# A change to a kernel

A Trainium2 kernel in Tile. Each change is traced through the code before it is run; then its result is given, and at the end why.

## The inputs

From the reference program:

~~~python
D_MODEL = 2048
BATCH = 1
SEQ = 256
DEPTH = 2
N_EVEN = (DEPTH + 1) // 2
N_ODD = DEPTH // 2
NORM_EPS = 1e-6
NEG_INF = -1e30
FORCE_SCORE = 1e30
TINY = 1e-30
D_A = D_MODEL
A_DK = 128
A_HEADS = D_A // 128
A_DV = D_A // A_HEADS
A_QK = A_HEADS * A_DK
A_CHUNK = 64
D_B = D_MODEL
B_HEADS = 16
B_DH = D_B // B_HEADS
B_KV = 4
B_HPG = B_HEADS // B_KV
B_KVW = B_KV * B_DH
CMP_LEN = 32
CMP_STRIDE = 16
SEL_LEN = 64
SEL_TOPK = 16
WIN = 512
WIN_QB = 128
SEL_QB = 32
D_RNN = 2560
RG_BLOCKS = 10
RG_BS = D_RNN // RG_BLOCKS
CONV_W = 4
RG_C = 8.0
EVEN_SIZES = (A_QK, A_QK, D_A, D_A, D_B, B_KVW, B_KVW, B_KVW, B_KVW, B_KVW, B_KVW, 3 * B_HEADS, D_B)
EVEN_IN = sum(EVEN_SIZES)
EVEN_SPLIT_AT = tuple(int(v) for v in np.cumsum(EVEN_SIZES)[:-1])
EVEN_MIX = D_A + D_B
kernel_name = "hybrid_hgrn2_nsa_rglru_trunk"
_first_inputs = setup_inputs
_narrow_inputs = setup_inputs
~~~

The reference program's inputs, by name, type and shape:

~~~text
x: float32 [1, 256, 2048]
norm_w: float32 [2, 2048]
final_norm_w: float32 [2048]
even_w_in: float32 [1, 2048, 15408]
even_w_out: float32 [1, 4096, 2048]
hgrn_lb_logits: float32 [1, 2048]
hgrn_norm_w: float32 [1, 2048]
cmp_pe_k: float32 [1, 32, 128]
cmp_w1_k: float32 [1, 4096, 128]
cmp_w2_k: float32 [1, 128, 128]
cmp_pe_v: float32 [1, 32, 128]
cmp_w1_v: float32 [1, 4096, 128]
cmp_w2_v: float32 [1, 128, 128]
odd_w_in: float32 [1, 2048, 5120]
odd_w_out: float32 [1, 2560, 2048]
rg_conv_w: float32 [1, 4, 2560]
rg_conv_b: float32 [1, 2560]
rg_w_a: float32 [1, 10, 256, 256]
rg_b_a: float32 [1, 2560]
rg_w_i: float32 [1, 10, 256, 256]
rg_b_i: float32 [1, 2560]
rg_lambda: float32 [1, 2560]
~~~

## The kernel

This version passes the check below.

~~~python
from contextlib import ExitStack, nullcontext
import numpy as np
import concourse.bass as bass
import concourse.tile as tile
from concourse import mybir
from concourse._compat import with_exitstack
F32 = mybir.dt.float32
F32R = mybir.dt.float32r
U8 = mybir.dt.uint8
AF = mybir.ActivationFunctionType
ALU = mybir.AluOpType
AX = mybir.AxisListType
PSUM = bass.MemoryType.PSUM
P = 128
T = 256
D = 2048
KT = D // P
UC = 256
KC = 4
EPS = 1e-6
WARM = 4
NEG = -1e30
TINY = 1e-30
HEADS = 16
SLOPES = [2.0 ** (-8.0 * (i + 1) / HEADS) for i in range(HEADS)]
SCALE = 128 ** -0.5
RNT = 20
AHEAD = 600
V_NW0, V_NW1, V_FW, V_LB, V_GAIN = 0, 16, 32, 48, 64
V_CW, V_CB, V_BA, V_BI, V_LAM = 80, 160, 180, 200, 220
V_PEK, V_PEV = 240, 272
NV = 304
C_ID, C_D0, C_D1, C_ROW, C_HEAD, NCONST = 0, 128, 400, 928, 929, 931
def shape_constants():
    c = np.zeros((P, NCONST), np.float32)
    i = np.arange(P)
    c[:, C_ID:C_ID + P] = np.eye(P)
    def follows(w, d):
        n = 4 if d else 2
        t = i[(i // w) % n >= max(d, 1)]
        return ((i[:, None] // (n * w) == t[None, :] // (n * w)) & (i[:, None] // w == t[None, :] // w - max(d, 1)))
    m = np.zeros((P, 4, 192), np.float32)
    m[:, 0, :64] = follows(1, 0)
    for r, w in ((1, 2), (2, 8)):
        m[:, r] = np.concatenate([follows(w, d) for d in (1, 2, 3)], axis=1)
    m[:, 3, :64] = follows(32, 0)
    ends = np.arange(16) * 16 + 31
    def dist(t, s):
        d = (t[:, None] - s[None, :]).astype(np.float32)
        return np.where(d >= 0, -d, np.float32(NEG))
    cmp0, cmp1 = dist(i, ends), dist(i + P, ends)
    cmp0[:, 15] = cmp1[:, 15] = NEG
    cmp0[:31] = 0.0
    near, far = dist(i, i), dist(i + P, i)
    c[:, C_D0:C_D0 + 272] = np.concatenate([cmp0, near, near], 1)
    c[:, C_D1:C_D1 + 528] = np.concatenate([cmp1, far, far, near, near], 1)
    c[:, C_ROW] = i >= 31
    for h in range(2):
        c[:, C_HEAD + h] = i // 16 % 2 == h
    return c, m
@with_exitstack
def trunk_kernel(ctx: ExitStack, tc: tile.TileContext, x, vecs, consts, blocks, w_in, w_vg, w_out,
                 w1, w2, o_in, o_gate, o_out, out):
    nc = tc.nc
    V, S, TE = nc.vector, nc.scalar, nc.tensor
    ctx.enter_context(tc.manual_schedule(engines={mybir.EngineType.PE}))
    cst = ctx.enter_context(tc.tile_pool(name="cst", bufs=1))
    raw = ctx.enter_context(tc.tile_pool(name="raw", bufs=4))
    spl = ctx.enter_context(tc.tile_pool(name="spl", bufs=3))
    acc = ctx.enter_context(tc.tile_pool(name="acc", bufs=2, space=PSUM))
    sd = ctx.enter_context(tc.tile_pool(name="sd", bufs=4, space=PSUM))
    def bank():
        return sd.tile([P, 512], F32, name="sb")
    vec = cst.tile([P, NV], F32, name="vec")
    con = cst.tile([P, NCONST], F32, name="con")
    w2_sb = cst.tile([P, 2, P], F32, name="w2_sb")
    hx = cst.tile([P, KT, 2, T], F32R, name="hx")
    rB = cst.tile([P, T], F32, name="rB")
    rT = cst.tile([P, 2], F32, name="rT")
    ssum = cst.tile([P, 2, T], F32, name="ssum")
    ones = cst.tile([P, P], F32, name="ones")
    eps = cst.tile([P, 1], F32, name="eps")
    V.memset(ones, 1.0)
    V.memset(eps, EPS)
    ident = con[:, C_ID:C_ID + P]
    def vcol(base, n=1):
        return vec[:, base:base + n]
    beside = []
    def start(chain):
        beside.append([chain, 0])
        advance(beside[-1])
    def advance(entry):
        try:
            entry[1] = next(entry[0])
        except StopIteration:
            beside.remove(entry)
    def tick():
        for entry in list(beside):
            entry[1] -= 1
            if entry[1] <= 0:
                advance(entry)
    def drain():
        while beside:
            tick()
    def split(dst_h, dst_l, src):
        S.copy(dst_h, src)
        V.tensor_tensor(dst_l, src, dst_h, op=ALU.subtract)
    def chunk(src, cols=KC * UC, pool=spl):
        r = raw.tile([P, KC * UC], F32, name="wr")
        nc.sync.dma_start(r[:, :cols] if len(src.shape) == 2 else
                          r[:, :cols].rearrange("p (k c) -> p k c", k=src.shape[1]), src)
        w = pool.tile([P, 2, KC * UC], F32R, name="w")
        with tc.high_priority(offset=AHEAD):
            split(w[:, 0, :cols], w[:, 1, :cols], r[:, :cols])
        return w
    def mm3(o, ah, al, bh, bl, start, stop):
        TE.matmul(o, ah, bh, start=start, stop=False, skip_group_check=True)
        TE.matmul(o, ah, bl, start=False, stop=False, skip_group_check=True)
        TE.matmul(o, al, bh, start=False, stop=stop, skip_group_check=True)
    def mm2(o, a, b, start, stop):
        TE.matmul(o, a[:, 0], b, start=start, stop=False, skip_group_check=True)
        TE.matmul(o[:, 0], a[:, 1], b[:, 0], start=False, stop=stop, skip_group_check=True)
    def unit_chunks(ps, srcs, act, cs, tok=False):
        last = len(srcs) - 1
        for c in cs:
            w = first_chunk.pop() if first_chunk else chunk(srcs[c])
            for n in range(2):
                for k in range(KC):
                    a = act(c * KC + k)
                    ns = slice(n * P, n * P + P)
                    wk = w[:, :, k * UC:(k + 1) * UC]
                    first, final = c == 0 and k == 0 and ps not in begun, c == last and k == KC - 1
                    if tok:
                        mm2(ps[:, n], a[:, :, ns], wk, first, final)
                    else:
                        mm2(ps[:, n], wk[:, :, ns], a, first, final)
            tick()
    def unit(srcs, act, tok=False):
        ps = acc.tile([P, 2, 2, T], F32, name="ps")
        unit_chunks(ps, srcs, act, range(len(srcs)), tok)
        return ps
    def two_units(srcs, act):
        pss = [acc.tile([P, 2, 2, T], F32, name="ps") for _ in srcs]
        n = len(srcs[0])
        for cs in (range(n - 1), (n - 1,)):
            for ps, s in zip(pss, srcs):
                unit_chunks(ps, s, act, cs)
        return pss
    def normed(dst, ps, pool, name="sg"):
        t = pool.tile([P, 2, T], F32, name=name)
        S.copy(t, ps[:, :, 1])
        V.tensor_tensor(dst, ps[:, :, 0], t, op=ALU.add)
        V.tensor_tensor(dst, dst, rB2(), op=ALU.mult)
    def normed_tok(dst, ps, pool, name="sg"):
        t = pool.tile([P, 2, UC], F32, name=name)
        for j in range(2):
            S.activation(t[:, j], ps[:, j, 1], AF.Copy, scale=rT[:, j:j + 1])
            V.scalar_tensor_tensor(dst[:, j], ps[:, j, 0], rT[:, j:j + 1], t[:, j], op0=ALU.mult, op1=ALU.add)
    def scaled_split(k, src, wcol):
        S.activation(hx[:, k, 0], src, AF.Copy, scale=wcol)
        V.scalar_tensor_tensor(hx[:, k, 1], src, wcol, hx[:, k, 0], op0=ALU.mult, op1=ALU.subtract)
    x_in = []
    def x_tile(pieces=1):
        c, n = len(x_in), KC // pieces
        xt = x0.tile([P, KC, T], F32, name="xt", bufs=4)
        x_in.append(xt)
        for i in range(0, KC, n):
            nc.sync.dma_start(xt[:, i:i + n], x[:, c * KC + i:c * KC + i + n])
            with tc.high_priority(offset=AHEAD):
                for j in range(i, i + n):
                    scaled_split(c * KC + j, xt[:, j], vcol(V_NW0 + c * KC + j))
            yield
    def begin(src, pieces):
        r = raw.tile([P, KC * UC], F32, name="wr")
        w = spl.tile([P, 2, KC * UC], F32R, name="w")
        n = KC * UC // pieces
        xs = x_tile(pieces)
        for i in range(pieces):
            cs = slice(i * n, (i + 1) * n)
            nc.sync.dma_start(r[:, cs], src[:, cs])
            with tc.high_priority(offset=AHEAD):
                split(w[:, 0, cs], w[:, 1, cs], r[:, cs])
            next(xs)
        first_chunk.append(w)
    first_chunk, begun = [], []
    def h_act(k):
        if k // KC >= len(x_in):
            next(x_tile())
        return hx[:, k]
    def unit_gate():
        ps = acc.tile([P, 2, 512], F32, name="ps")
        cols = UC + 48
        for k0 in range(0, KT, 3):
            n = min(3, KT - k0)
            w = chunk(w_vg[k0:k0 + n].rearrange("k p c -> p k c"), n * cols)
            for j in range(2):
                for k in range(n):
                    a = h_act(k0 + k)
                    ws = slice(k * cols, (k + 1) * cols)
                    ts = slice(j * P, (j + 1) * P)
                    mm3(ps[:, j, :cols], a[:, 0, ts], a[:, 1, ts], w[:, 0, ws], w[:, 1, ws],
                        k0 + k == 0, k0 + k == KT - 1)
            tick()
        return ps
    def even_unit(u, tok=False):
        u -= u > 46
        srcs = [w_in[u, c] for c in range(KT // KC)]
        return unit(srcs, h_act, tok)
    def rB2(n=2):
        return rB.unsqueeze(1).broadcast_to([P, n, T])
    def rms_scale(also_tokens):
        ps = bank()
        for i in range(1 if also_tokens else 2):
            TE.matmul(ps[:, :T], ones, ssum[:, i], start=(i == 0), stop=(also_tokens or i == 1))
        S.activation(rB, ps[:, :T], AF.Sqrt, bias=eps, scale=1.0 / D)
        V.reciprocal(rB, rB)
        if also_tokens:
            p2 = bank()
            for j in range(2):
                TE.matmul(p2[:, 2 * j:2 * j + 2], ssum[:, 0, j * P:(j + 1) * P], ones[:, 0:2],
                          start=(j == 0), stop=(j == 1), skip_group_check=True)
            S.activation(rT, p2.rearrange("p (a b) -> p a b", b=2)[:, 0:2, 0], AF.Sqrt, bias=eps, scale=1.0 / D)
            V.reciprocal(rT, rT)
    def layer_0_scale():
        part = x0.tile([P, 4, T], F32, name="part")
        for c, xt in enumerate(x_in):
            sq = x0.tile([P, KC, T], F32, name="sq", bufs=2)
            S.activation(sq, xt, AF.Square)
            V.tensor_reduce(part[:, c], sq.rearrange("p k t -> p t k"), axis=AX.X, op=ALU.add)
        V.tensor_tensor(part[:, 0:2], part[:, 0:2], part[:, 2:4], op=ALU.add)
        V.tensor_tensor(ssum[:, 0], part[:, 0], part[:, 1], op=ALU.add)
        yield 2
        rms_scale(True)
    nc.sync.dma_start(vec, vecs)
    tc.swap_default_side()
    yp = tc.alloc_tile_pool(name="yp", bufs=10)
    kv = tc.alloc_tile_pool(name="kv", bufs=1)
    tc.swap_default_side()
    x0 = tc.alloc_tile_pool(name="x0", bufs=1)
    def gated(pool, ps, name="tmp"):
        g = pool.tile([P, 2, T], F32, name=name)
        normed(g, ps, pool)
        s = pool.tile([P, 2, T], F32, name="sg")
        S.activation(s, g, AF.Tanh, scale=0.5)
        V.scalar_tensor_tensor(g, s, 1.0, g, op0=ALU.add, op1=ALU.mult)
        return g
    KH = kv.tile([P, 4, 528], F32R, name="KH")
    KL = kv.tile([P, 4, 528], F32R, name="KL")
    VH = kv.tile([P, 2, 2, 512], F32R, name="VH")
    VL = kv.tile([P, 2, 2, 512], F32R, name="VL")
    CV = kv.tile([96, 4, P], F32R, name="CV")
    gates = kv.tile([P, 2, 48], F32, name="gates")
    begin(w_in[40, 0], 2)
    kc_ps = [acc.tile([P, 2, 2, T], F32, name="ps") for _ in range(2)]
    zeros = cst.tile([P, 512], F32, name="zeros")
    V.memset(zeros, 0.0)
    for n in range(WARM):
        TE.matmul(kc_ps[n // 2][:, n % 2].rearrange("p a t -> p (a t)"), ones, zeros, start=True, stop=True,
                  skip_group_check=True)
    begun.extend(kc_ps)
    for c in range(KT // KC):
        for u in range(2):
            unit_chunks(kc_ps[u], [w_in[40 + u, i] for i in range(KT // KC)], h_act, (c,))
            if (c, u) == (2, 0):
                h_act(12)
        if c == 2:
            start(layer_0_scale())
    drain()
    x0.release()
    tc.swap_default_side()
    cm = tc.alloc_tile_pool(name="cm", bufs=2)
    nc.sync.dma_start(w2_sb, w2)
    kcs = []
    for which, vpe in ((0, V_PEK), (1, V_PEV)):
        kc = cm.tile([P, 66, 16], F32, name="kc")
        V.tensor_copy(kc[:, 64:66], vcol(vpe, 32).rearrange("p (a b) -> p a b", b=16))
        for u in range(2):
            ps = kc_ps[u] if which == 0 else even_unit(42 + u)
            normed(kc[:, 32 * u:32 * u + 32].rearrange("p (g m) b -> p g (m b)", g=2), ps, cm)
        kcs.append(kc)
    nc.sync.dma_start(con, consts)
    masks = cst.tile([P, 4, 192], U8, name="masks")
    lb = cst.tile([P, KT], F32, name="lb")
    lb1 = cst.tile([P, KT], F32, name="lb1")
    mk = cm.tile([P, 4, 192], F32, name="mk", bufs=1)
    nc.sync.dma_start(mk, blocks)
    V.tensor_copy(masks, mk)
    e = cm.tile([P, KT], F32, name="e", bufs=1)
    z = cm.tile([P, KT], F32, name="z", bufs=1)
    V.tensor_tensor(e, vcol(V_LB, 16), vcol(V_LB, 16), op=ALU.subtract)
    S.activation(e, e, AF.Exp)
    V.reciprocal(z, e)
    V.tensor_tensor(e, e, z, op=ALU.mult)
    V.tensor_tensor(lb, e, e, op=ALU.subtract)
    V.tensor_scalar(lb1, lb, -1.0, 1.0, op0=ALU.mult, op1=ALU.add)
    lam = vcol(V_LAM, RNT)
    ab = cm.tile([P, RNT], F32, name="ab", bufs=1)
    ex = cm.tile([P, RNT], F32, name="ex", bufs=1)
    zz = cm.tile([P, RNT], F32, name="zz", bufs=1)
    z2 = cm.tile([P, RNT], F32, name="z2", bufs=1)
    po = cm.tile([P, RNT], F32, name="po", bufs=1)
    cpos = cst.tile([P, RNT], F32, name="cpos")
    cneg = cst.tile([P, RNT], F32, name="cneg")
    V.tensor_scalar(ab, lam, -1.0, None, op0=ALU.mult)
    V.tensor_tensor(ab, ab, lam, op=ALU.max)
    S.activation(ex, ab, AF.Exp, scale=-1.0)
    V.tensor_scalar(z2, ex, 2.0, None, op0=ALU.add)
    V.reciprocal(z2, z2)
    V.tensor_tensor(zz, ex, z2, op=ALU.mult)
    V.tensor_tensor(z2, zz, zz, op=ALU.mult)
    V.memset(po, 1.0 / 19.0)
    for n in range(17, 0, -2):
        V.tensor_tensor(po, po, z2, op=ALU.mult)
        V.tensor_scalar(po, po, 1.0 / n, None, op0=ALU.add)
    V.tensor_tensor(po, po, zz, op=ALU.mult)
    V.tensor_scalar(ab, lam, -1.0, 0.0, op0=ALU.mult, op1=ALU.max)
    V.scalar_tensor_tensor(ab, po, 2.0, ab, op0=ALU.mult, op1=ALU.add)
    V.tensor_scalar(cpos, ab, 8.0, None, op0=ALU.mult)
    V.tensor_scalar(cneg, ab, -8.0, None, op0=ALU.mult)
    def compress(which, kc):
        pc = bank()
        for c in range(4):
            r = cm.tile([P, KC * UC], F32, name="w1", bufs=2)
            nc.sync.dma_start(r, w1[which, c])
            for i in range(8):
                b = 8 * c + i
                TE.matmul(pc[:, 66 * (b // 16):66 * (b // 16) + 66], r[:, i * P:(i + 1) * P], kc[:, :, b % 16],
                          start=(b == 0), stop=(b == 31), skip_group_check=True)
            yield 1
        ts = cm.tile([P, 2, 66], F32, name="cs", bufs=1)
        S.copy(ts, pc[:, :132].rearrange("p (a b) -> p a b", a=2))
        bias = cm.tile([P, 1], F32, name="cb", bufs=1)
        V.tensor_tensor(bias, ts[:, 0, 64:65], ts[:, 1, 65:66], op=ALU.add)
        hp = cm.tile([P, 4, 16], F32, name="hp", bufs=1)
        sg = cm.tile([P, 4, 16], F32, name="hs", bufs=1)
        V.memset(hp, 0.0)
        V.tensor_tensor(hp[:, :, 0:15], ts[:, 0, 0:64].rearrange("p (g m) -> p g m", g=4)[:, :, 0:15],
                        ts[:, 1, 0:64].rearrange("p (g m) -> p g m", g=4)[:, :, 1:16], op=ALU.add)
        V.tensor_scalar(hp[:, :, 0:15], hp[:, :, 0:15], bias, None, op0=ALU.add)
        S.activation(sg, hp, AF.Sigmoid)
        V.tensor_tensor(hp, hp, sg, op=ALU.mult)
        yield 2
        pc = bank()
        if which == 0:
            TE.matmul(pc[:, :64], w2_sb[:, 0], hp.rearrange("p g m -> p (g m)"), start=True, stop=True)
            cv = cm.tile([P, 4, 16], F32, name="cv", bufs=1)
            S.copy(cv, pc[:, :64].rearrange("p (g m) -> p g m", g=4))
            split(KH[:, :, 0:16], KL[:, :, 0:16], cv)
        else:
            hp6 = cm.tile([P, 4, 6, 16], F32, name="hp6", bufs=1)
            V.tensor_copy(hp6, hp.unsqueeze(2).broadcast_to([P, 4, 6, 16]))
            for g in range(4):
                TE.matmul(pc[:96, g * P:g * P + P], hp6[:, g].rearrange("p a m -> p (a m)"), w2_sb[:, 1],
                          start=(g == 0), stop=(g == 3), skip_group_check=True)
            cw = cm.tile([96, 4, P], F32, name="cw", bufs=1)
            S.copy(cw, pc[:96].rearrange("p (g d) -> p g d", g=4))
            S.copy(CV, cw)
            V.tensor_tensor(CV[64:96], cw[64:96], CV[64:96], op=ALU.subtract)
    start(compress(0, kcs[0]))
    for br, u0 in ((0, 44), (1, 48)):
        for u in range(2):
            ps = even_unit(u0 + u)
            t = cm.tile([P, 2, T], F32, name="tmp")
            normed(t, ps, cm)
            tv = t.rearrange("p g (b s) -> p g b s", b=2)
            def dst(k):
                return k[:, 2 * u:2 * u + 2, 16:528].rearrange("p g (b r s) -> p g b r s", b=2, r=2)[:, :, :, br]
            split(dst(KH), dst(KL), tv)
        if br == 0:
            start(compress(1, kcs[1]))
    for br, u0 in ((0, 46), (1, 50)):
        for u in range(2):
            t = cm.tile([P, 2, UC], F32, name="tmp")
            if br == 0 and u == 0:
                ps = unit_gate()
                for j in range(2):
                    S.activation(t[:, j], ps[:, j, :UC], AF.Copy, scale=rT[:, j:j + 1])
                    S.activation(gates[:, j], ps[:, j, UC:UC + 48], AF.Sigmoid, scale=rT[:, j:j + 1])
                V.tensor_scalar(gates, gates, 0.5, None, op0=ALU.mult)
            else:
                normed_tok(t, even_unit(u0 + u, tok=True), cm)
            split(VH[:, br, :, u * UC:(u + 1) * UC], VL[:, br, :, u * UC:(u + 1) * UC], t)
    drain()
    cm.release()
    at = tc.alloc_tile_pool(name="at", bufs=2)
    tc.swap_default_side()
    def attention(p, qh, ql):
        g = p // 2
        probs = []
        pc = at.tile([P, 2, 3, 2, 16], F32, name="pc")
        yield 2 + (p == 7)
        for j in range(2):
            nk = 272 if j == 0 else 528
            dd = con[:, C_D0:C_D0 + 272] if j == 0 else con[:, C_D1:C_D1 + 528]
            pr = at.tile([P, 2, nk], F32, name=f"pr{j}")
            mx = at.tile([P, 2, 3], F32, name="mx")
            zs = at.tile([P, 2, 3], F32, name="zs")
            def branch(h, br):
                return (pr[:, h, 0:16] if br == 0 else
                        pr[:, h, 16:nk].rearrange("p (b r s) -> p b r s", r=2, s=P)[:, :, br - 1])
            for h in range(2):
                qs = slice(j * P, (j + 1) * P)
                c0 = 0
                for wdt in ((272,) if j == 0 else (272, 256)):
                    ps = bank()
                    ks = slice(c0, c0 + wdt)
                    mm3(ps[:, :wdt], qh[:, h, qs], ql[:, h, qs], KH[:, g, ks], KL[:, g, ks], True, True)
                    V.scalar_tensor_tensor(pr[:, h, ks], dd[:, ks], SLOPES[2 * p + h] / SCALE, ps[:, :wdt],
                                           op0=ALU.mult, op1=ALU.add)
                    c0 += wdt
                V.tensor_reduce(mx[:, h, 1:3], pr[:, h, 16:nk].rearrange("p (b r s) -> p r b s", r=2, s=P),
                                axis=AX.XY, op=ALU.max)
                if j == 1 and h == 0:
                    yield 1
            V.tensor_reduce(mx[:, :, 0], pr[:, :, 0:16], axis=AX.X, op=ALU.max)
            V.tensor_scalar(mx, mx, -SCALE, None, op0=ALU.mult)
            for h in range(2):
                for br in range(3):
                    S.activation(branch(h, br), branch(h, br), AF.Exp, bias=mx[:, h, br:br + 1], scale=SCALE,
                                 accum_out=zs[:, h, br:br + 1])
            V.reciprocal(zs, zs)
            V.tensor_tensor(zs, zs, gates[:, j, 6 * p:6 * p + 6].rearrange("p (h b) -> p h b", h=2), op=ALU.mult)
            if j == 0:
                V.tensor_tensor(zs[:, :, 0], zs[:, :, 0],
                                con[:, C_ROW:C_ROW + 1].broadcast_to([P, 2]), op=ALU.mult)
            for h in range(2):
                V.tensor_scalar(pc[:, j, :, h], branch(h, 0).unsqueeze(1).broadcast_to([P, 3, 16]), zs[:, h, 0:1], None,
                                op0=ALU.mult)
                for br in range(1, 3):
                    V.tensor_scalar(branch(h, br), branch(h, br), zs[:, h, br:br + 1], None, op0=ALU.mult)
            probs.append(pr)
            yield 1 + j
        vs = slice(g * P, g * P + P)
        todo = []
        for j, pr in enumerate(probs):
            tiles = [(br, b) for br in range(2) for b in range(j + 1)]
            parts = []
            for b0 in range(0, len(tiles), 2):
                pt = bank()
                for i, (br, b) in enumerate(tiles[b0:b0 + 2]):
                    c0 = 16 + b * 256 + br * P
                    for h in range(2):
                        TE.transpose(pt[:, 256 * i + P * h:256 * i + P * h + P], pr[:, h, c0:c0 + P], ident)
                th = at.tile([P, 512], F32R, name="th")
                tl = at.tile([P, 512], F32R, name="tl")
                split(th, tl, pt)
                for i, (br, b) in enumerate(tiles[b0:b0 + 2]):
                    hs_ = slice(256 * i, 256 * i + 256)
                    parts.append((VH[:, br, b, vs], VL[:, br, b, vs], th[:, hs_], tl[:, hs_]))
            todo.append(parts)
            if j == 1:
                pt = bank()
                for i in range(2):
                    TE.transpose(pt[:96, i * P:i * P + P], pc[:, i].rearrange("p a h m -> p (a h m)"), ident)
                ct = at.tile([96, 2, 2, P], F32R, name="ct")
                for h in range(2):
                    src = pt[:96, 0:T].rearrange("p (j t) -> p j t", j=2)
                    hm = con[:96, C_HEAD + h:C_HEAD + h + 1]
                    S.activation(ct[:, :, h], src, AF.Copy, scale=hm)
                    V.scalar_tensor_tensor(ct[32:64, :, h], src[32:64], hm[32:64], ct[32:64, :, h],
                                           op0=ALU.mult, op1=ALU.subtract)
            yield 3 - j
        po = bank()
        for j, parts in enumerate(todo):
            for n, part in enumerate(parts):
                mm3(po[:, 256 * j:256 * j + 256], *part, j == 0 and n == 0, False)
            if j == 1:
                TE.matmul(po, CV[:, g], ct.rearrange("p j h t -> p (j h t)"), start=False, stop=True,
                          skip_group_check=True)
            yield 1
        y = at.tile([P, 2, T], F32, name="tmp")
        V.tensor_tensor(y.rearrange("p h (j t) -> p j h t", j=2), po.rearrange("p (j h t) -> p j h t", j=2, h=2),
                        sils[p].rearrange("p h (j t) -> p j h t", j=2), op=ALU.mult)
        yB.append(y_parts(y))
    def y_parts(y):
        yx = yp.tile([P, 2, 2, T], F32R, name="yx")
        split(yx[:, :, 0], yx[:, :, 1], y)
        return yx
    def hgrn_products(p):
        return (lambda: even_unit(8 + p)), (lambda: even_unit(p)), (lambda: even_unit(16 + p, tok=True))
    def query(p):
        ps = even_unit(32 + p)
        t = at.tile([P, 2, T], F32, name="tmp")
        normed(t, ps, at)
        qh = at.tile([P, 2, T], F32R, name="qh")
        ql = at.tile([P, 2, T], F32R, name="ql")
        split(qh, ql, t)
        start(attention(p, qh, ql))
    def gate(p):
        sils.append(gated(at, even_unit(52 + p), "sil"))
    yB, yA, sils = [], [], []
    for p in range(7):
        query(p)
        if p < 6:
            gate(p)
    query(7)
    gate(6)
    gate(7)
    first = list(hgrn_products(0))
    first[:2] = [lambda ps=f(): ps for f in first[:2]]
    drain()
    at.release()
    kv.release()
    tc.swap_default_side()
    X1 = tc.alloc_tile_pool(name="X1", bufs=1)
    tc.swap_default_side()
    x1 = X1.tile([P, KT, T], F32, name="x1")
    def y_act(ys):
        return lambda k: ys[k // 2][:, k % 2]
    def out_proj_b():
        for u in range(8):
            us = slice(2 * u, 2 * u + 2)
            xr = hg.tile([P, 2, T], F32, name="tmp")
            nc.sync.dma_start(xr, x[:, us])
            ps = unit([w_out[u, 4 + c] for c in range(4)], y_act(yB))
            V.tensor_tensor(x1[:, us], ps[:, :, 0], xr, op=ALU.add)
            V.tensor_tensor(x1[:, us], ps[:, :, 1], x1[:, us], op=ALU.add)
    hg = tc.alloc_tile_pool(name="hg", bufs=2)
    def hgrn_pair(p, ps_f, ps_q, ps_v):
        ps = ps_f()
        g = hg.tile([P, 2, T], F32, name="tmp")
        normed(g, ps, hg)
        f = hg.tile([P, 4, P], F32, name="f")
        k = hg.tile([P, 4, P], F32, name="k")
        f2 = f.rearrange("p (h j) t -> p h (j t)", h=2)
        k2 = k.rearrange("p (h j) t -> p h (j t)", h=2)
        S.activation(f2, g, AF.Sigmoid)
        S.activation(k2, g, AF.Sigmoid, scale=-1.0)
        for h in range(2):
            c = slice(2 * p + h, 2 * p + h + 1)
            V.tensor_scalar(f2[:, h], f2[:, h], lb1[:, c], lb[:, c], op0=ALU.mult, op1=ALU.add)
            V.tensor_scalar(k2[:, h], k2[:, h], lb1[:, c], None, op0=ALU.mult)
        V.tensor_scalar(f, f, TINY, None, op0=ALU.max)
        ps = ps_q()
        g = hg.tile([P, 2, T], F32, name="tmp")
        normed(g, ps, hg)
        s = hg.tile([P, 2, T], F32, name="sg")
        S.activation(s, g, AF.Sigmoid)
        q = hg.tile([P, 4, 192], F32, name="q")
        V.tensor_tensor(q[:, :, 0:P], g.rearrange("p h (j t) -> p (h j) t", t=P),
                        s.rearrange("p h (j t) -> p (h j) t", t=P), op=ALU.mult)
        v = hg.tile([P, 2, UC], F32, name="v")
        start(hgrn(p, q, f, k, v))
        normed_tok(v, ps_v(), hg)
    def hgrn(p, q, f, k, v):
        def halves(t, w):
            return t.rearrange("p j (n a w) -> p (j n) a w", a=2, w=w)
        qe = q[:, :, 0:P].rearrange("p j (n a) -> p j n a", a=2)
        fe = f.rearrange("p j (n a) -> p j n a", a=2)
        qo = q[:, :, P:192]
        qg = hg.tile([P, 4, P], F32, name="qg")
        kg = hg.tile([P, 4, P], F32, name="kg")
        qge = qg.rearrange("p j (n a) -> p j n a", a=2)
        kge = kg.rearrange("p j (n a) -> p j n a", a=2)
        ke = k.rearrange("p j (n a) -> p j n a", a=2)
        V.tensor_tensor(qo, qe[:, :, :, 1], fe[:, :, :, 1], op=ALU.mult)
        V.tensor_tensor(qge[:, :, :, 0], qe[:, :, :, 0], fe[:, :, :, 0], op=ALU.mult)
        V.tensor_tensor(qge[:, :, :, 1], qo, fe[:, :, :, 0], op=ALU.mult)
        V.tensor_tensor(kge[:, :, :, 0], ke[:, :, :, 0], fe[:, :, :, 1], op=ALU.mult)
        V.tensor_copy(kge[:, :, :, 1], ke[:, :, :, 1])
        gend = hg.tile([P, 4 * 64], F32, name="g2")
        V.tensor_tensor(gend.rearrange("p (j n) -> p j n", j=4), fe[:, :, :, 0], fe[:, :, :, 1], op=ALU.mult)
        att = hg.tile([P, 4, P], F32, name="att")
        yield 3
        odd = att.rearrange("p j (n a) -> p j n a", a=2)[:, :, :, 1]
        for b in range(2):
            ps = bank()
            for i in range(2):
                j = 2 * b + i
                TE.matmul(ps[:, 192 * i:192 * i + 192], k[:, j], q[:, j], start=(i == 0), stop=(i == 1),
                          skip_group_check=True)
            pv = ps[:, :384].rearrange("p (j c) -> p j c", j=2)
            V.tensor_tensor(att[:, 2 * b:2 * b + 2], pv[:, :, 0:P],
                            ident.unsqueeze(1).broadcast_to([P, 2, P]), op=ALU.mult)
            V.copy_predicated(odd[:, 2 * b:2 * b + 2], masks[:, 0, 0:64].unsqueeze(1).broadcast_to([P, 2, 64]),
                              pv[:, :, P:192])
        def grow(w, gend):
            nb = 4 * P // (2 * w)
            gp = gend.rearrange("p (n a) -> p n a", a=2)
            qv, kv_ = halves(qg, w), halves(kg, w)
            V.tensor_tensor(qv[:, :, 1], qv[:, :, 1], gp[:, :, 0:1].broadcast_to([P, nb, w]), op=ALU.mult)
            V.tensor_tensor(kv_[:, :, 0], kv_[:, :, 0], gp[:, :, 1:2].broadcast_to([P, nb, w]), op=ALU.mult)
            if w < 64:
                g2 = hg.tile([P, nb], F32, name=f"g{2 * w}", bufs=1)
                V.tensor_tensor(g2, gp[:, :, 0], gp[:, :, 1], op=ALU.mult)
                return g2
        for m, w in ((1, 2), (2, 8)):
            n = P // (4 * w)
            qx = hg.tile([P, 4, 192], F32, name="qx")
            x1_ = qx[:, :, 0:96].rearrange("p j (n c) -> p j n c", n=n)
            x2_ = qx[:, :, 96:160].rearrange("p j (n c) -> p j n c", n=n)
            x3_ = qx[:, :, 160:192].rearrange("p j (n c) -> p j n c", n=n)
            qv = qg.rearrange("p j (n c) -> p j n c", n=n)
            kv_ = kg.rearrange("p j (n c) -> p j n c", n=n)
            gv = gend.rearrange("p (j n a) -> p j n a", j=4, a=4)
            def q_(b):
                return qv[:, :, :, b * w:b * w + w]
            def k_(b):
                return kv_[:, :, :, b * w:b * w + w]
            def g_(b):
                return gv[:, :, :, b:b + 1].broadcast_to([P, 4, n, w])
            S.copy(x1_, qv[:, :, :, w:])
            V.tensor_tensor(x2_[:, :, :, 0:w], q_(2), g_(1), op=ALU.mult)
            V.tensor_tensor(x2_[:, :, :, w:], q_(3), g_(2), op=ALU.mult)
            V.tensor_tensor(x3_, x2_[:, :, :, w:], g_(1), op=ALU.mult)
            yield 1
            pss = []
            for h in range(2):
                ps = bank()
                for i in range(2):
                    TE.matmul(ps[:P - w, 192 * i:192 * i + 192], kg[:, 2 * h + i, 0:P - w], qx[:, 2 * h + i],
                              start=(i == 0), stop=(i == 1), skip_group_check=True)
                pss.append(ps)
            V.tensor_tensor(q_(1), q_(1), g_(0), op=ALU.mult)
            V.tensor_tensor(q_(2), x2_[:, :, :, 0:w], g_(0), op=ALU.mult)
            V.tensor_tensor(q_(3), x3_, g_(0), op=ALU.mult)
            g2 = hg.tile([P, 3, 4 * n], F32, name=f"g{w}")
            gf = gend.rearrange("p (n a) -> p n a", a=4)
            V.tensor_tensor(g2[:, 0], gf[:, :, 2], gf[:, :, 3], op=ALU.mult)
            V.tensor_tensor(g2[:, 1], gf[:, :, 1], g2[:, 0], op=ALU.mult)
            V.tensor_tensor(g2[:, 2], gf[:, :, 0], g2[:, 1], op=ALU.mult)
            V.tensor_tensor(k_(2), k_(2), g_(3), op=ALU.mult)
            for b in range(2):
                gb = g2[:, 1 - b].rearrange("p (j n) -> p j n", j=4).unsqueeze(3).broadcast_to([P, 4, n, w])
                V.tensor_tensor(k_(b), k_(b), gb, op=ALU.mult)
            gend = g2[:, 2]
            s1 = P - w
            for h in range(2):
                av = att[:s1, 2 * h:2 * h + 2].rearrange("p j (n c) -> p j n c", n=n)
                pv = pss[h][:s1, 0:384].rearrange("p (j c) -> p j c", j=2)
                c0 = 0
                for d in range(1, 4):
                    cols = 32 * (4 - d)
                    V.copy_predicated(av[:, :, :, d * w:],
                                      masks[:s1, m, c0:c0 + cols].rearrange("p (n c) -> p n c", n=n).unsqueeze(1)
                                      .broadcast_to([s1, 2, n, cols // n]),
                                      pv[:, :, c0:c0 + cols].rearrange("p j (n c) -> p j n c", n=n))
                    c0 += cols
            if w == 2:
                yield 1
        yield 1
        ps = bank()
        w = 32
        for j in range(4):
            TE.matmul(ps[:P - w, 64 * j:64 * j + 64], kg[:, j, 0:P - w],
                      qg[:, j].rearrange("p (n a w) -> p n a w", a=2, w=w)[:, :, 1],
                      start=(j == 0), stop=(j == 3), skip_group_check=True)
        gend = grow(w, gend)
        V.copy_predicated(att[:P - w].rearrange("p j (n a w) -> p j n a w", a=2, w=w)[:, :, :, 1],
                          masks[:P - w, 3, 0:64].rearrange("p (n w) -> p n w", w=w).unsqueeze(1)
                          .broadcast_to([P - w, 4, 2, w]),
                          ps[:P - w, 0:256].rearrange("p (j n w) -> p j n w", j=4, w=w))
        yield 1
        ps = bank()
        for j in range(4):
            TE.matmul(ps[:64, 64 * j:64 * j + 64], kg[:, j, 0:64], qg[:, j, 64:128],
                      start=(j == 0), stop=(j == 3), skip_group_check=True)
        S.copy(att[:64, :, 64:128], ps[:64, :256].rearrange("p (j c) -> p j c", j=4))
        grow(64, gend)
        yield 1
        ps = bank()
        for h in range(2):
            TE.matmul(ps[:, P * h:P * h + P], kg[:, 2 * h], qg[:, 2 * h + 1], start=(h == 0), stop=(h == 1),
                      skip_group_check=True)
        far = hg.tile([P, 2, P], F32, name="far", bufs=1)
        S.copy(far, ps[:, :256].rearrange("p (h c) -> p h c", h=2))
        yield 1
        po = bank()
        for h in range(2):
            vs = slice(h * P, h * P + P)
            o0 = po[:, 256 * h:256 * h + P]
            o1 = po[:, 256 * h + P:256 * h + 2 * P]
            TE.matmul(o0, att[:, 2 * h], v[:, 0, vs], start=(h == 0), stop=True, skip_group_check=True)
            TE.matmul(o1, att[:, 2 * h + 1], v[:, 1, vs], start=False, stop=False, skip_group_check=True)
            TE.matmul(o1, far[:, h], v[:, 0, vs], start=False, stop=True, skip_group_check=True)
        pov = po.rearrange("p (j d) -> p j d", d=P)
        o2 = hg.tile([P, 4, P], F32, name="wk")
        m = hg.tile([P, 4], F32, name="m")
        S.activation(o2, pov, AF.Square)
        V.tensor_reduce(m, o2, axis=AX.X, op=ALU.add)
        S.activation(m, m, AF.Sqrt, bias=eps, scale=1.0 / P)
        V.reciprocal(m, m)
        on = hg.tile([P, 4, P], F32, name="wk")
        V.tensor_tensor(on, pov, m.unsqueeze(2).broadcast_to([P, 4, P]), op=ALU.mult)
        yield 3
        pt = bank()
        for j in range(4):
            TE.transpose(pt[:, P * j:P * j + P], on[:, j], ident)
        ot = yp.tile([P, 2, T], F32, name="yx")
        for h in range(2):
            S.activation(ot[:, h], pt[:, T * h:T * h + T], AF.Copy, scale=vcol(V_GAIN + 2 * p + h))
        ots.append(ot)
    ots = []
    for p in range(8):
        hgrn_pair(p, *(first if p == 0 else hgrn_products(p)))
        if p == 1:
            out_proj_b()
    for p in range(8):
        g = gated(hg, even_unit(24 + p))
        V.scalar_tensor_tensor(g, g, 0.5, ots[p], op0=ALU.mult, op1=ALU.mult)
        yA.append(y_parts(g))
    hg.release()
    def add_squares(u, pool):
        s = pool.tile([P, 2, T], F32, name="sg")
        S.activation(ssum if u == 0 else s, x1[:, 2 * u:2 * u + 2], AF.Square)
        if u:
            V.tensor_tensor(ssum, ssum, s, op=ALU.add)
    at = tc.alloc_tile_pool(name="od", bufs=2)
    for u in range(8):
        ps = unit([w_out[u, c] for c in range(4)], y_act(yA))
        us = slice(2 * u, 2 * u + 2)
        for i in range(2):
            V.tensor_tensor(x1[:, us], ps[:, :, i], x1[:, us], op=ALU.add)
        for k in (2 * u, 2 * u + 1):
            scaled_split(k, x1[:, k], vcol(V_NW1 + k))
        add_squares(u, at)
    def layer_1_scale():
        yield 3
        rms_scale(False)
    start(layer_1_scale())
    hs = []
    def rg_block(n, ps):
        xp = at.tile([P, 2, T + 3], F32, name="xp")
        V.memset(xp[:, :, 0:3], 0.0)
        normed(xp[:, :, 3:], ps, at)
        xc = at.tile([P, 2, T], F32, name="xc")
        for i in range(2):
            c = 2 * n + i
            V.tensor_scalar(xc[:, i], xp[:, i, 3:], vcol(V_CW + 60 + c), vcol(V_CB + c), op0=ALU.mult, op1=ALU.add)
            for j in range(3):
                V.scalar_tensor_tensor(xc[:, i], xp[:, i, j:j + T], vcol(V_CW + 20 * j + c), xc[:, i],
                                       op0=ALU.mult, op1=ALU.add)
        ch = at.tile([P, 2, T], F32R, name="xch")
        cl = at.tile([P, 2, T], F32R, name="xcl")
        split(ch, cl, xc)
        w = chunk(o_gate[n], pool=at)
        yield 8
        r = at.tile([P, 2, T], F32, name="r")
        ig = at.tile([P, 2, T], F32, name="ig")
        for m, (dst, vb) in enumerate(((r, V_BA), (ig, V_BI))):
            pg = bank()
            for i in range(2):
                for k in range(2):
                    ws = slice(m * 512 + k * 256 + i * P, m * 512 + k * 256 + i * P + P)
                    mm3(pg[:, i * T:(i + 1) * T], w[:, 0, ws], w[:, 1, ws], ch[:, k], cl[:, k], i == 0 and k == 0, k == 1)
            for i in range(2):
                S.activation(dst[:, i], pg[:, i * T:(i + 1) * T], AF.Sigmoid, bias=vcol(vb + 2 * n + i))
        a = at.tile([P, 2, T], F32, name="a")
        for i in range(2):
            c = 2 * n + i
            S.activation(a[:, i], r[:, i], AF.Exp, scale=cneg[:, c:c + 1])
            S.activation(r[:, i], r[:, i], AF.Tanh, scale=cpos[:, c:c + 1])
        m = at.tile([P, 2, T], F32, name="m")
        S.activation(m, a, AF.Square)
        V.scalar_tensor_tensor(m, m, 1.0, r, op0=ALU.add, op1=ALU.mult)
        V.tensor_scalar(m, m, 0.0, None, op0=ALU.max)
        S.activation(m, m, AF.Sqrt)
        V.tensor_tensor(ig, ig, xc, op=ALU.mult)
        V.tensor_tensor(m, m, ig, op=ALU.mult)
        hr = at.tile([P, 2, T], F32, name="hr", bufs=4)
        for i in range(2):
            V.tensor_tensor_scan(hr[:, i], a[:, i], m[:, i], 0.0, op0=ALU.mult, op1=ALU.add)
        hs.append(hr)
    yO = []
    for m in range(12):
        if m < 10:
            start(rg_block(m, unit([o_in[m, c] for c in range(4)], h_act)))
        if m >= 2:
            n = m - 2
            g = gated(at, unit([o_in[10 + n, c] for c in range(4)], h_act))
            V.scalar_tensor_tensor(g, g, 0.5, hs[n], op0=ALU.mult, op1=ALU.mult)
            yO.append(y_parts(g))
    total = bank()
    def sum_squares(sq, first, final):
        TE.matmul(total[:, :T], ones, sq, start=first, stop=final)
    def all_but_last():
        V.tensor_tensor(ssum[:, 0], ssum[:, 0], ssum[:, 1], op=ALU.add)
        yield 2
        sum_squares(ssum[:, 0], True, False)
    for u in range(8):
        if u == 7:
            start(all_but_last())
        if u == 0:
            early = two_units([[o_out[v, c] for c in range(5)] for v in range(2)], y_act(yO))
        ps = early[u] if u < 2 else unit([o_out[u, c] for c in range(5)], y_act(yO))
        if u < 7:
            us = slice(2 * u, 2 * u + 2)
            for i in range(2):
                V.tensor_tensor(x1[:, us], ps[:, :, i], x1[:, us], op=ALU.add)
            add_squares(u, at)
        for n in range(2):
            k = 2 * u + n
            if u == 7:
                sq = at.tile([P, 2, T], F32, name="sg")
                for i in range(2):
                    V.tensor_tensor(x1[:, k], ps[:, n, i], x1[:, k], op=ALU.add)
                S.activation(sq[:, 0], x1[:, k], AF.Square)
                sum_squares(sq[:, 0], False, n == 1)
            V.tensor_scalar(x1[:, k], x1[:, k], vcol(V_FW + k), None, op0=ALU.mult)
    S.activation(rB, total[:, :T], AF.Sqrt, bias=eps, scale=1.0 / D)
    after = nullcontext()
    for j in range(2):
        ts = slice(j * P, (j + 1) * P)
        with after:
            V.reciprocal(rB[:, ts], rB[:, ts])
        for c in range(4):
            cs = slice(4 * c, 4 * c + 4)
            done = V.tensor_tensor(x1[:, cs, ts], x1[:, cs, ts], rB[:, ts].unsqueeze(1).broadcast_to([P, 4, P]),
                                   op=ALU.mult)
            nc.sync.dma_start(out[:, cs, ts], x1[:, cs, ts])
        after = tc.issue_after(done.ins)
    at.release()
    X1.release()
    yp.release()
def _units(w, kc=KC):
    k, c = w.shape
    w = w.reshape(k // (P * kc), kc, P, c // UC, UC)
    return np.ascontiguousarray(w.transpose(3, 0, 2, 1, 4)).reshape(c // UC, k // (P * kc), P, kc * UC)
def _cols(v):
    return np.asarray(v).reshape(-1, P).T
def layout(i):
    i = {k: np.asarray(v) for k, v in i.items()}
    wi = i["even_w_in"][0]
    consts, blocks = shape_constants()
    v0, g0 = 46 * UC, 52 * UC
    vecs = np.concatenate(
        [_cols(i["norm_w"][0]), _cols(i["norm_w"][1]), _cols(i["final_norm_w"]), _cols(i["hgrn_lb_logits"][0]),
         _cols(i["hgrn_norm_w"][0])] + [_cols(i["rg_conv_w"][0, j]) for j in range(4)] +
        [_cols(i["rg_conv_b"][0]), _cols(i["rg_b_a"][0]), _cols(i["rg_b_i"][0]), _cols(i["rg_lambda"][0]),
         i["cmp_pe_k"][0].T, i["cmp_pe_v"][0].T], axis=1)
    w1 = np.stack([i["cmp_w1_k"][0], i["cmp_w1_v"][0]]).reshape(2, 4, 8, P, P).transpose(0, 1, 3, 2, 4)
    gate = np.stack([i["rg_w_a"][0], i["rg_w_i"][0]], axis=1)
    gate = gate.reshape(10, 2, 2, P, 256).transpose(0, 3, 1, 2, 4).reshape(10, P, 1024)
    return {
        "x": i["x"][0].T.reshape(KT, P, T).transpose(1, 0, 2),
        "vecs": vecs,
        "consts": consts,
        "blocks": blocks,
        "w_in": _units(np.concatenate([wi[:, :v0], wi[:, v0 + UC:g0], wi[:, g0 + 48:]], axis=1)),
        "w_vg": np.concatenate([wi[:, v0:v0 + UC], wi[:, g0:g0 + 48]], axis=1).reshape(KT, P, UC + 48),
        "w_out": _units(i["even_w_out"][0]),
        "w1": w1.reshape(2, 4, P, 1024),
        "w2": np.stack([i["cmp_w2_k"][0], i["cmp_w2_v"][0]], axis=1),
        "o_in": _units(i["odd_w_in"][0]),
        "o_gate": gate,
        "o_out": _units(i["odd_w_out"][0]),
    }
def kernel(**inputs):
    import concourse.bacc as _bacc
    import concourse.tile as _tile
    from concourse import mybir as _mybir
    from concourse.bass_utils import run_bass_kernel_spmd as _run
    nc = _bacc.Bacc("TRN2", target_bir_lowering=False, num_devices=1)
    arrays, args = {}, []
    for name, a in layout(inputs).items():
        a = np.ascontiguousarray(a)
        arrays[f"in_{name}"] = a
        args.append(nc.dram_tensor(f"in_{name}", a.shape, _mybir.dt.from_np(a.dtype), kind="ExternalInput").ap())
    args.append(nc.dram_tensor("out_0", (P, KT, T), _mybir.dt.float32, kind="ExternalOutput").ap())
    with _tile.TileContext(nc) as tc:
        trunk_kernel(tc, *args)
    r = _run(nc, [arrays], core_ids=[0])
    got = np.asarray(r.results[0]["out_0"])
    return np.ascontiguousarray(got.transpose(1, 0, 2).reshape(D, T).T).reshape(1, T, D)
~~~

## The check

Each version is built for the chip and then run in the instruction-level simulator with its race detector on. The run must end, and the outputs must be finite and agree with the reference within bounds. A version can fail by a data race, a semaphore race, a deadlock, NaN or inf, wrong values, a read of memory that it has not written, or a refusal by the build. The simulator fills memory that was never written with NaN and refuses most reads of bytes that still belong to an earlier tile. Tile gives a tile its slot at its first write; tiles of one tag take their slots in the order in which the code first writes them, while other ready work may be reordered; a deadlock over slots is found when the kernel is built.

## Change 1, to the kernel above

~~~diff
--- before.py
+++ after.py
@@ -252,10 +252,10 @@
     gates = kv.tile([P, 2, 48], F32, name="gates")
     begin(w_in[40, 0], 2)
     kc_ps = [acc.tile([P, 2, 2, T], F32, name="ps") for _ in range(2)]
-    zeros = cst.tile([P, 512], F32, name="zeros")
-    V.memset(zeros, 0.0)
+    zeros = cst.tile([P, 512], F32R, name="zeros")
+    V.memset(zeros.bitcast(F32), 0.0)
     for n in range(WARM):
-        TE.matmul(kc_ps[n // 2][:, n % 2].rearrange("p a t -> p (a t)"), ones, zeros, start=True, stop=True,
+        TE.matmul(kc_ps[n // 2 % 2][:, n % 2].rearrange("p a t -> p (a t)"), zeros[:, :P], zeros, start=True, stop=True,
                   skip_group_check=True)
     begun.extend(kc_ps)
     for c in range(KT // KC):
~~~

### Trace

1. The diff, hunk by hunk.
- `zeros` in pool `cst` (bufs=1) changes dtype from F32 to F32R, shape [P, 512] unchanged, 2048 bytes per partition either way.
- The memset now writes `zeros.bitcast(F32)`, the same bytes viewed as F32.
- The warm-up matmul writes `kc_ps[n // 2 % 2]` instead of `kc_ps[n // 2]`; its stationary operand becomes `zeros[:, :P]` instead of `ones`; the moving operand stays `zeros`, now F32R.

2. Index by hand, WARM = 4. n=0: 0//2%2 = 0, half 0. n=1: tile 0, half 1. n=2: 1%2 = 1, half 0. n=3: tile 1, half 1. These are the same four targets as `n // 2` gave. Each `kc_ps[i]` is [P, 2, 2, T] F32, which is 4096 bytes, two banks; `[:, n % 2]` is 2*256 = 512 fp32, exactly one bank. No index goes out of range.

3. Operand legality. `TE.matmul(out, zeros[:, :P], zeros)`: stationary [128, 128] F32R, moving [128, 512] F32R, output [128, 512] F32. Both operands now share F32R. The kernel elsewhere multiplies F32R by F32R in `mm2`: `TE.matmul(o, a[:, 0], b, ...)` with `w` and `hx` tiles both F32R, moving size 2*256 = 512. The form and width therefore match printed lines that build. Stationary and moving reading overlapping bytes are two reads, so no hazard exists between them.

4. Does the producer of an F32R operand matter? Every other F32R tile (`w`, `hx`, `KH`, `yx`, `ct`) is written by an instruction whose output AP is F32R, through `split` or `scaled_split`. Here the memset writes through an F32 view. If the builder required F32R matmul inputs to be produced as F32R, this would be a refusal. The printed lines show no such check, and the Trainium skill does not say that one exists. The bytes are 0.0, which any rounding leaves unchanged, so the value side closes. The legality of an F32 writer feeding an F32R read stays unproved by the printed lines.

5. Does `bitcast` on the tile keep dependency tracking? The argument is `zeros.bitcast(F32)`, a view of the same tile, equal element size, so shape [P, 512] stays. Other lines call methods on tiles directly, such as `rB.unsqueeze(1)` and `f.rearrange(...)`, and their accesses are tracked to the tile. The first write of `zeros` is this memset, which gives it its slot; the matmuls follow it in code and read after it. All 512 columns are covered, and `zeros[:, :P]` is columns 0..127, so nothing unwritten is read.

6. What do the warm-up results mean to later groups? `begun.extend(kc_ps)` makes `first = c == 0 and k == 0 and ps not in begun` false, so the real matmuls run with start=False throughout and accumulate on what the warm-up left. Before: ones.T @ zeros = 0. After: zeros.T @ zeros = 0. Both leave 0.0 over the whole bank. The Trainium skill's PSUM page says that a start matmul clears the has_written bits of its bank and quadrants, then sets them for what it writes. With M = 128 and 512 columns, all four quadrants and all 512 columns of each bank are written and set. Later `mm2` calls with start=False add onto 0.0. The sum is unchanged.

7. Is M still 128? `zeros[:, :P]` has 128 columns, as `ones` [P, P] had, so all 128 partitions of the PSUM tile are written. Nothing is left as NaN.

8. Does `ones` lose anything? `ones` is still read in `rms_scale` and in `sum_squares`, and `V.memset(ones, 1.0)` remains. The warm-up no longer reads it; its later readers, with F32 operands `ssum[:, i]` and `sq`, keep their own dependency on the memset. PE is manually scheduled, so PE order is code order: warm-up, then chunk matmuls. The warm-up waits only on the `zeros` memset, whose engine V also serves `split`. No PE result feeds that memset, so no cycle arises.

9. Space: `zeros` keeps 2048 bytes per partition, and PSUM tiles are untouched. Slot order in `acc` and `cst` does not change.

10. Timing of the warm-up: F32R may run faster than F32, which shortens the warm period; this touches speed alone. The simulator's cross-engine waits come from tile tracking and do not depend on duration.

11. Weighing. Values, indices, bits, coverage and order all close. The riskiest new access is the F32R read of `zeros` after the write `V.memset(zeros.bitcast(F32), 0.0)`; that memset covers every byte before the first matmul. The remaining risk is a builder rule on who may produce an F32R operand, which no printed line shows. The forecast is that the version passes.

Verdict before the run: it passes the check (chance of passing: 83 in 100).

### Result

The version passed the check.

## Why change 1 passed

A near version was refused by the build:

~~~text
AssertionError: memset: ap has dtype dt.float32r, which MEMSET cannot write (the compiler back end fails NEFF generation with NCC_IXCG864, an ISA check); memset a float32 bitcast of the access pattern instead, ap.bitcast(dt.float32), which fills it with the constant's float32 bits (a float32r matmul truncates the low 12 mantissa bits of whatever the tile holds)
  line 861, in kernel: trunk_kernel(tc, *args)
  line 256, in trunk_kernel: V.memset(zeros, 0.0)
~~~

From that version to this one:

~~~diff
--- before.py
+++ after.py
@@ -254,5 +254,5 @@
     kc_ps = [acc.tile([P, 2, 2, T], F32, name="ps") for _ in range(2)]
     zeros = cst.tile([P, 512], F32R, name="zeros")
-    V.memset(zeros, 0.0)
+    V.memset(zeros.bitcast(F32), 0.0)
     for n in range(WARM):
         TE.matmul(kc_ps[n // 2 % 2][:, n % 2].rearrange("p a t -> p (a t)"), zeros[:, :P], zeros, start=True, stop=True,
~~~

The change could most easily have broken at the fill of `zeros`, now `cst.tile([P, 512], F32R, name="zeros")`. The near version differs only in that fill: it kept `V.memset(zeros, 0.0)`, and the build stopped there with "ap has dtype dt.float32r, which MEMSET cannot write". The line `V.memset(zeros.bitcast(F32), 0.0)` gives the instruction a float32 view of the same 2048 bytes per partition, which is the form the message asks for. The rule comes from the message, not from a skill page. The message adds that a float32r matmul truncates the low 12 mantissa bits of what the tile holds; 0.0 has none to lose.

The rest keeps its meaning. With `WARM = 4`, `n // 2 % 2` gives 0, 0, 1, 1, the same as `n // 2`. The stationary operand `zeros[:, :P]` still has 128 columns, so each warm-up matmul writes 128 partitions by 512 columns of 0.0 with `start=True`. That matters because `begun.extend(kc_ps)` leaves the real groups without a start flag: they add onto those zeros. The Trainium skill's page on PSUM states that a matmul without the first flag adds where the written bit is set. `ones` times `zeros` gave the same 0.0 before.

On a chip. No chip run of this version is shown, and a pass in the simulator leaves that open.

The trace in hindsight. The forecast was right. Steps 2, 6 and 7 decided the values: same targets, 0.0 in all four banks, 128 partitions written. Step 4 asked the right question, about the writer of an F32R tile, but left it open; it and step 11 rested on unseen builder rules. The result settles that a float32 view written by memset may feed an F32R matmul. The trace did not name the rule that the near version's message shows, that MEMSET cannot write float32r, so it did not see what the bitcast is there to prevent. Step 10's speed remark is a guess, not run. Step 4 is false in one detail: it says that every other F32R tile, `ct` among them, is written through `split` or `scaled_split`. `ct` is written by `S.activation(ct[:, :, h], src, AF.Copy, scale=hm)` and a `V.scalar_tensor_tensor`, and `CV` by `S.copy(CV, cw)` and a `V.tensor_tensor`. Their outputs are F32R all the same, so the forecast does not change.

To carry over. When a tile filled by memset is retyped to float32r, check that the memset is given a float32 bitcast of it, and that matmuls which seed a later group without a start flag still write the same zeros over the same partitions and columns.
